# A change to a kernel

A Trainium2 kernel in raw Bass for eight cores. Each change is traced through the code before it is run; then its result is given, and at the end why.

## The inputs

From the reference program:

~~~python
D_MODEL = 1024
BATCH = 8
SEQ = 2048
DEPTH = 1
MEM_LEN = 256
ATT_HEADS = 8
ATT_KV_HEADS = 2
ATT_HEAD_DIM = 64
ATT_WIDTH = ATT_HEADS * ATT_HEAD_DIM
ATT_KV_WIDTH = ATT_KV_HEADS * ATT_HEAD_DIM
WINDOW = 128
ATT_BLOCK = 128
ROPE_THETA = 500000.0
ROPE_DIM = ATT_HEAD_DIM // 4
HG_HEADS = 4
HG_DIM = 128
HG_WIDTH = HG_HEADS * HG_DIM
HG_CHUNK = 64
MIX_WIDTH = ATT_WIDTH + HG_WIDTH
IN_COLS = ATT_WIDTH + 2 * ATT_KV_WIDTH + 4 * HG_WIDTH
X_HEADS = 4
X_HEAD_DIM = D_MODEL // X_HEADS
FFN_HIDDEN = -(-8 * D_MODEL // (3 * 256)) * 256
RMS_EPS = 1e-6
def setup_inputs(seed: int = 0) -> dict:
    key = jax.random.key(seed)
    ks = jax.random.split(key, 20)
    f32 = jnp.float32
    def w(k, shape, fan_in):
        return jax.random.normal(k, shape, f32) * (fan_in ** -0.5)
    def gain(k, shape):
        return 1.0 + 0.02 * jax.random.normal(k, shape, f32)
    x = jax.random.normal(ks[0], (BATCH, SEQ, D_MODEL), f32)
    mem = jax.random.normal(ks[1], (BATCH, MEM_LEN, D_MODEL), f32)
    offset = jax.random.randint(ks[2], (BATCH, 1), 0, 4096, dtype=jnp.int32)
    positions = offset + jnp.arange(SEQ, dtype=jnp.int32)[None, :]
    return {
        'x': x,
        'mem': mem,
        'positions': positions,
        'norm_mix': gain(ks[3], (DEPTH, D_MODEL)),
        'w_in': w(ks[4], (DEPTH, D_MODEL, IN_COLS), D_MODEL),
        'att_sinks': 0.5 * jax.random.normal(ks[5], (DEPTH, ATT_HEADS), f32),
        'att_out_gain': gain(ks[6], (DEPTH, ATT_WIDTH)),
        'hg_lb_logits': 0.5 * jax.random.normal(ks[7], (DEPTH + 1, HG_WIDTH), f32),
        'hg_out_gain': gain(ks[8], (DEPTH, HG_WIDTH)),
        'w_out': w(ks[9], (DEPTH, MIX_WIDTH, D_MODEL), MIX_WIDTH),
        'norm_xattn': gain(ks[10], (DEPTH, D_MODEL)),
        'norm_mem': gain(ks[11], (DEPTH, D_MODEL)),
        'w_xq': w(ks[12], (DEPTH, D_MODEL, D_MODEL), D_MODEL),
        'w_xkv': w(ks[13], (DEPTH, D_MODEL, 2 * D_MODEL), D_MODEL),
        'w_xo': w(ks[14], (DEPTH, D_MODEL, D_MODEL), D_MODEL),
        'norm_ffn': gain(ks[15], (DEPTH, D_MODEL)),
        'w_gate_up': w(ks[16], (DEPTH, D_MODEL, 2 * FFN_HIDDEN), D_MODEL),
        'w_down': w(ks[17], (DEPTH, FFN_HIDDEN, D_MODEL), FFN_HIDDEN),
        'norm_final': gain(ks[18], (D_MODEL,)),
    }
~~~

## The kernel

This version passes the check below. Parts that the changes do not touch are left out, as marked.

~~~python
import numpy as np
import concourse.bass as bass
import concourse.mybir as mybir
from concourse.bass_utils import run_bass_kernel_spmd
F32 = mybir.dt.float32
BF16 = mybir.dt.bfloat16
I32 = mybir.dt.int32
AF = mybir.ActivationFunctionType
ALU = mybir.AluOpType
S = 2048
DM = 1024
G = 512
# ... lines 13 to 51 left out
    def tick(self, key=None):
        self.n += 1
        if key is not None:
            self.log[key] = self.n
        return self.sem, self.step
    def at(self, key):
        return self.sem, self.log.get(key, 0) * self.step
# ... lines 59 to 62 left out
        self.before = None
# ... lines 64 to 67 left out
    def take(self, key, after=None):
        after, self.before = after or self.before, key
        return self._event(("back", after))
    def fill(self, key, tally):
        self.log["full", key] = (tally.name, tally.n)
    def back(self, key, tally):
        self.log["back", key] = (tally.name, tally.n)
    def full(self, key):
        return self._event(("full", key))
# ... lines 77 to 82 left out
O_QKV = 143360
O_HG = 151552
O_HTF = O_HG + 16384
O_TAIL = O_HTF + 32768 + 1536
NSLOT = 22
RING0 = 16
def _alloc(nc):
    M = Mem()
    M.xT = nc.dram_tensor("xT", [DM, S], F32, kind="ExternalInput").ap()
    M.memT = nc.dram_tensor("memT", [DM, MEM], F32, kind="ExternalInput").ap()
    M.pos = nc.dram_tensor("pos", [128, S], I32, kind="ExternalInput").ap()
    M.wu = nc.dram_tensor("wu", [NU, 128, 1024], F32, kind="ExternalInput").ap()
    M.prm = nc.dram_tensor("prm", [128, NPRM], F32, kind="ExternalInput").ap()
    M.cst = nc.dram_tensor("cst", [128, 6 * 128], F32, kind="ExternalInput").ap()
    M.yT = nc.dram_tensor("yT", [DM, S], F32, kind="ExternalOutput").ap()
    M.kvs = nc.dram_tensor("kvs", [128, 16 * MEM], BF16).ap()
    M.yv = M.yT.rearrange("(c p) t -> p c t", p=128)
    M.xv = M.xT.rearrange("(c p) t -> p c t", p=128)
    M.mv = M.memT.rearrange("(c p) t -> p c t", p=128)
    base = (nc.sbuf_base + 63) // 64 * 64
    def at(name, off, shape, dt):
        return nc.alloc_sbuf_tensor_at(name, shape, dt, offset=base + off)
# ... lines 105 to 115 left out
    M.X = [at("X%d" % g, O_X + 16384 * g, [128, 8, G], F32) for g in range(NGRP)]
    M.W = at("W", O_W, [128, NSLOT, 1024], BF16)
    M.H1 = [at("H1%d" % i, O_H1 + 8192 * i, [128, 8, G], BF16) for i in range(2)]
    M.ATT = [at("ATT%d" % i, O_MIX + 4096 * i, [128, 4, G], BF16) for i in range(2)]
    M.REC = [at("REC%d" % i, O_MIX + 8192 + 4096 * i, [128, 4, G], BF16) for i in range(2)]
    M.QA = at("QA", O_QKV, [128, 4, G], BF16)
    M.KA = at("KA", O_QKV + 4096, [128, 2, G], BF16)
    M.VA = at("VA", O_QKV + 6144, [128, 8, 128], BF16)
    new = run(O_X + 3 * 16384, O_W)
    M.COS = new("COS", [128, G], F32)
    M.SIN = new("SIN", [128, G], F32)
    M.T1 = new("T1", [128, G], F32)
    M.T2 = new("T2", [128, G], F32)
    M.PT = [new("PT%d" % i, [128, G], BF16) for i in range(4)]
    M.E = [new("E%d" % i, [128, G], BF16) for i in range(2)]
    M.QC = [new("QC%d" % i, [128, G], BF16) for i in range(2)]
    new = run(O_HG, nc.sbuf_usable_end - base)
    M.TH = [new("TH%d" % i, [128, G], F32) for i in range(2)]
    M.SQ = [new("SQ%d" % i, [128, G], F32) for i in range(2)]
    M.LG = [new("LG%d" % i, [128, G], F32) for i in range(2)]
    M.EN = [new("EN%d" % i, [128, G], F32) for i in range(2)]
    M.RO = [new("RO%d" % i, [128, G], F32) for i in range(2)]
    M.SG = [new("SG%d" % i, [128, G], F32) for i in range(2)]
    M.VR = [new("VR%d" % i, [128, G], BF16) for i in range(2)]
    M.QT = [new("QT%d" % i, [128, G], BF16) for i in range(2)]
    M.KT = [new("KT%d" % i, [128, G], BF16) for i in range(2)]
    M.KD = [new("KD%d" % i, [128, G], BF16) for i in range(2)]
    M.ST = [new("ST%d" % i, [128, 128], F32) for i in range(4)]
    M.SC = [new("SC%d" % i, [128, 128], F32) for i in range(4)]
    M.SGB = [new("SGB%d" % i, [128, 7, 128], BF16) for i in range(2)]
    M.SGC = [new("SGC%d" % i, [128, 128], BF16) for i in range(4)]
    M.AT = [new("AT%d" % i, [128, 2, G], F32) for i in range(2)]
    M.RA = new("RA", [128, 256], F32)
    assert 2 * O_HTF == 2 * O_HG + 32768
    new = run(O_TAIL, nc.sbuf_usable_end - base)
    M.DEN = new("DEN", [128, G], F32)
    M.NQ = [new("NQ%d" % i, [128, G], BF16) for i in range(2)]
    M.NR = new("NR", [128, G], F32)
    M.CB = new("CB", [128, 6, 128], BF16)
    M.PRM = new("PRM", [128, NPRM], F32)
    M.RST = new("RST", [128, G], BF16)
    M.LBT = new("LBT", [128, 20], F32)
    M.ES = new("ES", [128, 4], F32)
    M.EB = new("EB", [128, 4], F32)
    M.AQ = at("AQ", O_HG + 7 * 2048, [128, 2, G], BF16)
    M.MEMX = at("MEMX", O_X, [128, 8, MEM], F32)
    M.KV = at("KV", O_X, [128, 16, MEM], BF16)
    M.MN = at("MN", O_X + 8192, [128, 8, MEM], BF16)
    M.MQ = at("MQ", O_X + 12288, [128, 8, MEM], BF16)
    M.XVT = at("XVT", O_MIX, [128, 8, MEM], BF16)
    M.XW = at("XW", O_QKV, [128, 2, 1024], BF16)
    M.XE = [[at("XE%d%d" % (i, k), O_QKV + 4096 + 2048 * i + 1024 * k, [128, G], BF16) for k in range(2)] for i in range(2)]
    M.XO = [at("XO%d" % i, O_HG + 8192 * i, [128, 8, G], BF16) for i in range(2)]
    M.HTF = [at("HTF%d" % g, O_HTF + 8192 * g, [128, 8, G], BF16) for g in range(NGRP)]
    M.HID = at("HID", O_H1, [128, 8, S], BF16)
# ... lines 171 to 177 stand in the diff
    M.IDENT = M.CB[:, 0, :]
    M.ONES = M.CB[:, 1, :]
    M.PSW = M.CB[:, 2, :]
    M.MCUR = M.CB[:, 3, :]
    M.MPREV = M.CB[:, 4, :]
    M.MBLK = M.CB[:, 5, :]
    return M
KIND = {"f": 0, "q": 1, "v": 2, "g": 3}
NHALF = 8
# ... lines 187 to 195 stand in the diff
    v = [("hv", 2 * hi), ("hv", 2 * hi + 1)]
    if hi == 7:
        xa, wo = [("xa", p) for p in range(8)], [("wout", 2, m) for m in range(4)]
        return [v[0], xa[0], [wo[0], xa[1]], v[1], xa[2], [wo[1], xa[3]], xa[4], [wo[2], xa[5]], xa[6], [wo[3], xa[7]]]
    if hi == 0:
        return [None, None, None, None, v[0], None, None, v[1], None, None]
    if hi == 2:
        kv = [("kv", p) for p in range(8)]
        return [kv[0], v[0], kv[1], kv[2], kv[3], v[1], kv[4], kv[5], kv[6], kv[7]]
    if k == 0:
        return [("wout", g - 2, m) for m in range(8)] + v
    q = [(x, g + 1) for x in QKV]
    return v + q[0:3] + [None] + q[3:7]
def works(hi, s):
    work = slots(hi)[s]
    return work if isinstance(work, list) else [work] if work else []
def ring_units(hi):
    lst = []
    for s in range(10):
        for work in works(hi, s):
            if work[0] == "kv":
                lst += [("kv", 2 * work[1] + k) for k in range(2)]
            elif work[0] == "xa":
                lst += [("xq", work[1] + k) for k in range(2 if work[1] % 2 == 0 else 0)]
            elif work[0] != "hv":
                lst.append(work)
    return lst
def _ring():
    lst = [(x, 0) for x in QKV[0:6]]
    for hi in range(NHALF):
        lst += ring_units(hi)
    return lst + [("wout", 2, m) for m in range(4, 8)] + [("xo", u) for u in range(6)] + [("wout", 3, m) for m in range(8)]
# ... lines 228 to 230 left out
def slot_of(key):
# ... lines 232 to 234 left out
    if key in (("xo", 6), ("xo", 7)):
        return NSLOT + key[1] - 6
    if key == ("q3", 0):
        return slot_of(("hg", "g", 3))
    if key in RINGPOS:
        return RINGPOS[key]
    return (RING0 + key[1]) % NSLOT
def held(s):
    return ("hg", {v: k for k, v in KIND.items()}[s // 2 % 4], 2 * (s // 8) + s % 2)
def unit_of(key):
    kind = key[0]
    if kind == "hg":
        return U_HG + 4 * key[2] + {"f": 0, "q": 1, "g": 2, "v": 3}[key[1]]
    if kind in QKV:
        return {"k": U_KA, "v": U_VA, "qr": U_QR, "q0": U_QA, "q1": U_QA + 1, "q2": U_QA + 2, "q3": U_QA + 3}[kind]
    return {"wout": U_WO, "kv": U_KV, "xq": U_XQ, "xo": U_XO, "ffn": U_FFN}[kind] + key[-1]
class Plan:
    def __init__(self, nc, book):
        self.T = {}
        for name in (
            "none",
            "pe_sum", "pe_proj", "pe_att", "pe_hg",
            "act_sq", "act_r", "act_copy", "act_exp", "act_gate", "act_sin", "act_set",
            "dve_h", "dve_x", "dve_rope", "dve_ang", "dve_mask", "dve_mix", "dve_scan", "dve_state", "dve_copy", "dve_set",
            "dve_gate", "dve_sq", "pool_state", "pool_sq",
        ):
            self.T[name] = Tally(nc, name, book)
        for name in ["in_prm", "in_cst", "in_pos", "in_mem", "out_y", "in_kr", "in_qr0", "in_qr1", "in_qr2", "in_qr3", "out_kv", "in_xk", "in_xv"] + ["in_x0%d" % c for c in range(8)] + ["in_x%s%d" % (s, k) for s in ("1", "0r", "2", "3s", "2r", "3") for k in range(2)]:
            self.T[name] = Tally(nc, name, book, 16)
        for i in range(NSLOT + 2):
            self.T["w%d" % i] = Tally(nc, "w%d" % i, book, 16)
        def bufs(name, n):
            return [Buf("%s%d" % (name, i), book, self.T) for i in range(n)]
        self.ps = bufs("ps", 8)
# ... lines 269 to 275 stand in the diff
        self.vr, self.qt, self.kt, self.kd = bufs("vr", 2), bufs("qt", 2), bufs("kt", 2), bufs("kd", 2)
        self.pt, self.e, self.qc = bufs("pt", 4), bufs("e", 2), bufs("qc", 1)[0]
        self.at, self.ra, self.den = bufs("at", 2), bufs("ra", 1)[0], bufs("den", 1)[0]
        self.att, self.rec = bufs("att", 2), bufs("rec", 2)
        self.qa, self.ka, self.va = bufs("qa", 1)[0], bufs("ka", 2), bufs("va", 2)
# ... lines 281 to 287 stand in the diff
        for b in self.bufs:
            b.before = None
    def dense(self, key):
        self.bank[key] = self.turn
        self.turn = (self.turn + 1) % 3
        return self.bank[key]
def swa_combos(n):
    return [(kt, gg) for kt in ([1] if n == 0 else [0, 1]) for gg in range(2)]
def hg_bank(i):
    return 5 - i % 2
def hg_obank(i):
    return 5 + i % 2
def hg_sbank(i):
    return 3 + 2 * (i % 2)
def _ffn_order(t):
    n = len(THIRDS[t])
    if t == 0:
        return [(0, 0), (0, 1), (0, 2), (1, 0), (1, 1), (1, 2), (0, 3), (1, 3)] + [(jj, g) for jj in range(2, n) for g in range(NGRP)]
    return [(jj, g) for jj in range(n) for g in range(NGRP)]
FIN = [(0, 0, G), (1, 0, G), (2, 0, G), (3, 0, G // 2), (3, G // 2, G // 2)]
FFN_ORDER = [_ffn_order(t) for t in range(3)]
FFN_BASE = [0, 24, 46]
def pe_program(nc, M, P):
    pe, T, PS = nc.tensor, P.T, P.ps
    ONES, IDENT, PSW = M.ONES, M.IDENT, M.PSW
    seen = set()
    def weight(key):
        s = slot_of(key)
        pe.wait_ge(*P.w[s].full(key))
        return M.W[:, s, :] if s < NSLOT else M.XW[:, s - NSLOT, :]
    def done(key, tally="pe_proj"):
        P.w[slot_of(key)].back(key, T[tally])
    def one_sum(tag, g, c, nq):
        b = c % nq
        pe.wait_ge(*P.nq[b].full((tag, g, c)))
        if c == 0:
            pe.wait_ge(*PS[3].take((tag, g)))
        pe.matmul(M.PS[3][:, :], lhsT=ONES, rhs=M.NQ[b][:, :], start=c == 0, stop=c == 7).then_inc(*T["pe_sum"].tick())
        P.nq[b].back((tag, g, c), T["pe_sum"])
        if c == 7:
            PS[3].fill((tag, g), T["pe_sum"])
    def sums(tag, g, nq):
        for c in range(8):
            one_sum(tag, g, c, nq)
    def half_sums(hi, cs):
        if hi in SUMS:
            tag, g = SUMS[hi]
# ... lines 335 to 351 stand in the diff
        pb = P.dense(key)
        for c in range(8):
            if (tag, g) not in seen:
                pe.wait_ge(*T["dve_h"].at((tag, c, g)))
            if c == 0:
                pe.wait_ge(*PS[pb].take(key))
            mm = pe.matmul(M.PS[pb][:, :], lhsT=w[:, c * 128:(c + 1) * 128], rhs=h[:, c, :], start=c == 0, stop=c == 7)
        seen.add((tag, g))
        mm.then_inc(*T["pe_proj"].tick(key))
        PS[pb].fill(key, T["pe_proj"])
    def proj_tokens(wkey, key, g):
        w = weight(wkey)
        pb = P.dense(key)
        h = M.H1[g % 2]
        pe.wait_ge(*PS[pb].take(key))
        for tt in range(4):
            for c in range(8):
                mm = pe.matmul(M.PS[pb][:, tt * 128:(tt + 1) * 128], lhsT=h[:, c, tt * 128:(tt + 1) * 128], rhs=w[:, c * 128:(c + 1) * 128],
                               start=c == 0, stop=c == 7)
        mm.then_inc(*T["pe_proj"].tick(key))
        PS[pb].fill(key, T["pe_proj"])
    def hg(kind, i):
        g, hd = divmod(i, 4)
        wkey = ("hg", kind, hd)
        if kind == "v":
            proj_tokens(wkey, ("h" + kind, i), g)
        else:
            proj(wkey, ("h" + kind, i), "n1", g, M.H1[g % 2])
        if g == NGRP - 1:
            done(wkey)
# ... lines 382 to 407 left out
    def wout(g, m):
        def full(c):
            if m > 0:
                return []
            return [T["dve_mix"].at(("att", c, g))] if c < 4 else [T["dve_mix"].at(("rec", 4 * g + c - 4))]
        proj_add(("wout", g, m), ("wout", g, m), lambda c: M.ATT[g % 2][:, c, :] if c < 4 else M.REC[g % 2][:, c - 4, :], full, 8)
        done(("wout", g, m))
        if m == 7:
            P.att[g % 2].back(g, T["pe_proj"])
            P.rec[g % 2].back(g, T["pe_proj"])
    def mem_sums():
        pe.wait_ge(*T["pool_sq"].at("mem"))
        pe.wait_ge(*PS[3].take(("mem", 0)))
        for c in range(8):
            mm = pe.matmul(M.PS[3][:, 0:MEM], lhsT=ONES, rhs=M.MQ[:, c, :], start=c == 0, stop=c == 7)
        mm.then_inc(*T["pe_sum"].tick())
        PS[3].fill(("mem", 0), T["pe_sum"])
# ... lines 425 to 437 left out
    def xa(p):
# ... lines 439 to 441 left out
        w = [weight(("xq", 2 * h + k)) for k in range(2)]
# ... lines 443 to 453 left out
        if part == 1:
            for k in range(2):
                done(("xq", 2 * h + k))
# ... lines 457 to 459 left out
    def xb(h):
        if h == 0:
            pe.wait_ge(*T["in_xv"].at(0))
        w = [weight(("xo", 2 * h + k)) for k in range(2)]
# ... lines 464 to 471 left out
        for k in range(2):
            done(("xo", 2 * h + k))
    def xo(g, m):
        key = ("xo", g, m)
# ... lines 476 to 480 left out
        for c in range(8):
            if m == 0:
                pe.wait_ge(*T["dve_mix"].at(("xo", g, c)))
# ... lines 484 to 488 left out
        if m == 7:
            P.xo[g % 2].back(g, T["pe_proj"])
# ... lines 491 to 493 left out
    def slot(hi, s):
        for work in works(hi, s):
            if work[0] == "hv":
                hg("v", work[1])
            elif work[0] == "wout":
                wout(*work[1:])
            elif work[0] == "kv":
                kv(work[1])
            elif work[0] == "xa":
# ... lines 503 to 562 left out
    def hg_SS(i):
# ... lines 564 to 566 left out
        pe.matmul(M.PS[sb][:, :], lhsT=ONES, rhs=M.KD[j][:, :], start=True, stop=True).then_inc(*T["pe_hg"].tick())
        PS[sb].fill(("ss", i), T["pe_hg"])
        P.kd[j].back(("o2", i), T["pe_hg"])
    def swa_sc(n, part):
# ... lines 571 to 584 left out
        if part == 1 and j == 0 and g > 0:
            P.ka[(g - 1) % 2].back(g - 1, T["pe_att"])
        if part == 1 and j == 3:
            P.qa.back(g, T["pe_att"])
    def swa_av(n):
        g, j = divmod(n, 4)
        if j == 0:
            pe.wait_ge(*P.va[g % 2].full(g))
# ... lines 593 to 602 left out
        if j == 0 and g > 0:
            P.va[(g - 1) % 2].back(g - 1, T["pe_att"])
        pe.wait_ge(*PS[7].take(("den", n)))
        for idx, (kt, gg) in enumerate(combos):
            mm = pe.matmul(M.PS[7][gg * 64:(gg + 1) * 64, :], lhsT=ONES[:, 0:64], rhs=M.PT[idx][:, :], start=idx // 2 == 0, stop=idx // 2 == last)
# ... lines 608 to 611 left out
    def att_sum(hp):
        pe.wait_ge(*PS[3].take(("att", hp)))
        pe.wait_ge(*P.en[1].full(("aq", hp)))
        for b in range(2):
            for hh in range(4):
                mm = pe.matmul(M.PS[3][:, b * 128:(b + 1) * 128], lhsT=ONES, rhs=M.AQ[:, b, hh * 128:(hh + 1) * 128], start=hh == 0, stop=hh == 3)
        mm.then_inc(*T["pe_att"].tick())
        PS[3].fill(("att", hp), T["pe_att"])
        P.en[1].back(("aq", hp), T["pe_att"])
    def half(hi):
        a, b, c, d = 2 * hi, 2 * hi + 1, 2 * hi - 2, 2 * hi - 1
        n0, n1 = 2 * hi, 2 * hi + 1
# ... lines 624 to 650 left out
        swa_sc(n0, 0)
# ... lines 652 to 655 left out
        swa_sc(n0, 1)
# ... lines 657 to 660 left out
        swa_av(n0)
# ... lines 662 to 673 left out
    def x_scores(n):
# ... lines 675 to 677 left out
        for kt in range(2):
# ... lines 679 to 681 left out
            for c in range(8):
                if ("n2", g) not in seen:
                    pe.wait_ge(*T["dve_h"].at(("n2", c, g)))
# ... lines 685 to 688 left out
            seen.add(("n2", g))
            mm.then_inc(*T["pe_proj"].tick(key))
            PS[pb].fill(key, T["pe_proj"])
        if h == 3:
            P.h1[g % 2].back(("n2", g), T["pe_proj"])
# ... lines 694 to 696 left out
    def x_den(n):
        pe.wait_ge(*P.xt[n % 2].full(n))
        pe.wait_ge(*PS[3].take(("xd", n)))
        pe.matmul(M.PS[3][:, :], lhsT=ONES, rhs=M.XT[n % 2][:, :], start=True, stop=True).then_inc(*T["pe_att"].tick())
        P.xt[n % 2].back(n, T["pe_att"])
        PS[3].fill(("xd", n), T["pe_att"])
    def x_fill(n, k):
        g, h = ITEMS[n]
        if g == 0:
            wout(3, 2 * h + k)
        else:
            xo(g - 1, 2 * h + k)
    pe.wait_ge(*T["in_cst"].at(0))
    sums("n1", 0, 4)
    for x in QKV:
        qkv(x, 0)
        if x == "v":
            swap("k", 0)
        if x == "q0":
            swap("qr", 0)
    for hi in range(NHALF):
        half(hi)
    hg("g", 14)
    hg_T(14)
    wout(2, 4)
    wout(2, 5)
    hg_U(14)
    hg_A(14)
    wout(2, 6)
    hg_T(15)
    wout(2, 7)
    hg_A(15)
    hg("g", 15)
    x_scores(0)
    hg_U(15)
    hg_O(14)
    xb(0)
    hg_O(15)
    xb(1)
    att_sum(7)
    hg_SS(14)
    xb(2)
    hg_SS(15)
    xb(3)
# ... lines 741 to 746 stand in the diff
        if n in XSUMS:
            x_sum(*XSUMS[n])
    for m in range(8):
        xo(3, m)
        if m == 5:
            x_sum("n3", 2)
    def down(t, m, g, nj):
        wkey = ("ffn", FFN_BASE[t] + 2 * nj + m)
        proj_add(wkey, ("hid", t, m, g), lambda c: M.HID[:, c, g * G:(g + 1) * G], lambda c: [T["dve_mix"].at(("hid", t, c, g))] if m == 0 else [], nj)
        if g == NGRP - 1:
            done(wkey)
    def fin_down(p, m):
        g, t0, n = FIN[p]
        wkey, key = ("ffn", FFN_BASE[2] + 2 * len(THIRDS[2]) + m), ("fin", p, m)
        w = weight(wkey)
        pb = P.dense(key)
        for c in range(len(THIRDS[2])):
            if m == 0:
                pe.wait_ge(*T["dve_mix"].at(("hid", 2, c, g)))
            if c == 0:
                pe.wait_ge(*PS[pb].take(key))
            mm = pe.matmul(M.PS[pb][:, 0:n], lhsT=w[:, c * 128:(c + 1) * 128], rhs=M.HID[:, c, g * G + t0:g * G + t0 + n], start=c == 0, stop=c == len(THIRDS[2]) - 1)
        mm.then_inc(*T["pe_proj"].tick(key))
        PS[pb].fill(key, T["pe_proj"])
        if p == len(FIN) - 1:
            done(wkey)
    def fin_sums(p, cs):
        n = FIN[p][2]
        for c in cs:
            pe.wait_ge(*P.fq[c].full((p, c)))
            if c == 0:
                pe.wait_ge(*PS[3].take(("fin", p)))
            pe.matmul(M.PS[3][:, 0:n], lhsT=ONES, rhs=M.FQ[c][:, 0:n], start=c == 0, stop=c == 7).then_inc(*T["pe_sum"].tick())
            P.fq[c].back((p, c), T["pe_sum"])
            if c == 7:
                PS[3].fill(("fin", p), T["pe_sum"])
    pair = 0
    for t, J in enumerate(THIRDS):
        last_jj = [max(i for i, (x, _) in enumerate(FFN_ORDER[t]) if x == jj) for jj in range(len(J))]
        for k, (jj, g) in enumerate(FFN_ORDER[t]):
            for r in range(2):
# ... lines 788 to 790 left out
                for c in range(8):
                    if t == 0 and jj == 0 and r == 0:
                        pe.wait_ge(*T["dve_h"].at(("n3", c, g)))
# ... lines 794 to 801 left out
            if t == 0 and (jj, g) == (0, 2):
                x_sum("n3", 3)
# ... lines 804 to 817 left out
def act_program(nc, M, P):
    act, T, PS = nc.scalar, P.T, P.ps
    def root(key, pb, buf, dst, ncol, inv_n, after=None):
# ... lines 821 to 827 left out
    def square(tag, g, c, nq, src, ready, ncol=G, after=None):
        b = c % nq
        act.wait_ge(*ready)
        act.wait_ge(*P.nq[b].take((tag, g, c), after))
        act.activation(out=M.NQ[b][:, 0:ncol], in_=src, func=AF.Square).then_inc(*T["act_sq"].tick((tag, g, c)))
        P.nq[b].fill((tag, g, c), T["act_sq"])
# ... lines 834 to 837 left out
    def half_squares(hi, cs):
# ... lines 839 to 841 left out
        for c in cs:
            if tag == "n1":
                square(tag, g, c, 2, M.X[min(g, 2)][:, c, :], x_ready(g, c))
            else:
                square(tag, g, c, 2, M.X[g][:, c, :], T["dve_x"].at(("wout", g, c)))
    def copy_out(dst, key, pcols=G, src=None):
# ... lines 848 to 851 left out
    def qc_copy(x, g):
        pb = P.bank[x, g]
        if x in ("q0", "q1", "q2", "q3"):
            if x == "q0":
                act.wait_ge(*P.qa.take(g))
            copy_out(M.QA[:, int(x[1]), :], (x, g))
            return
        if x == "k":
            act.wait_ge(*P.ka[g % 2].take(g, g - 2))
# ... lines 861 to 867 left out
    def va_copy(g):
        act.wait_ge(*P.va[g % 2].take(g, g - 2))
        copy_out(M.VA[:, 4 * (g % 2):4 * (g % 2) + 4, :].rearrange("p a b -> p (a b)"), ("v", g))
        P.va[g % 2].fill(g, T["act_copy"])
# ... lines 872 to 917 left out
    def hg_o2(i):
# ... lines 919 to 921 left out
        act.activation(out=M.KD[j][:, :], in_=M.PS[xb][:, :], func=AF.Square).then_inc(*T["act_sq"].tick(("o2", i)))
        P.kd[j].fill(("o2", i), T["act_sq"])
# ... lines 924 to 942 left out
    def att_sq(hp):
        act.wait_ge(*P.at[hp % 2].full(hp))
        act.wait_ge(*P.en[1].take(("aq", hp)))
        act.activation(out=M.AQ[:, :, :], in_=M.AT[hp % 2][:, :, :], func=AF.Square).then_inc(*T["act_sq"].tick())
        P.en[1].fill(("aq", hp), T["act_sq"])
    def att_root(hp):
        root(("att", hp), 3, P.ra, M.RA, 256, 1.0 / 512)
    def norm_root(tag, g):
        root((tag, g), 3, P.nr, M.NR, MEM if tag == "mem" else G, 1.0 / DM)
    def slot(hi, s):
        for work in works(hi, s):
            if work[0] == "hv":
                hg_v(work[1])
            elif work[0] == "v":
                va_copy(work[1])
            elif work[0] == "kv":
                kv_copy(work[1])
            elif work[0] == "xa":
                xa_copy(work[1])
            elif work[0] != "wout":
                qc_copy(*work)
    def kv_copy(p):
        if p % 2 == 0:
            copy_out(M.KV[:, 2 * p:2 * p + 2, :].rearrange("p a b -> p (a b)"), ("kv", p))
    def xa_copy(p):
        h, b = p // 2, 2 * (p % 2)
        s = ASLOT[2 * b]
        if h == 0:
            for k in range(2):
                act.wait_ge(*P.w[s + k].take("a", held(s + k)))
        pb = P.bank["xa", h, b]
        act.wait_ge(*PS[pb].full(("xa", h, b)))
        act.copy(out=M.W[:, s:s + 2, h * MEM:(h + 1) * MEM], in_=M.PS[pb][:, :].rearrange("p (a b) -> p a b", a=2)).then_inc(*T["act_copy"].tick(("xa", h, b)))
        PS[pb].back(("xa", h, b), T["act_copy"])
    def xb_copy(h):
        for b in (0, 2):
# ... lines 979 to 992 stand in the diff
            act.wait_ge(*PS[pb].full(("xs", n, kt)))
            act.wait_ge(*P.xe[2 * (n % 2) + kt].take(n))
            act.activation(out=M.XE[n % 2][kt][:, :], in_=M.PS[pb][:, :], func=AF.Exp, scale=1.0 / 16).then_inc(*T["act_exp"].tick())
            PS[pb].back(("xs", n, kt), T["act_exp"])
            P.xe[2 * (n % 2) + kt].fill(n, T["act_exp"])
    def half(hi):
        a, b, c, d = 2 * hi, 2 * hi + 1, 2 * hi - 2, 2 * hi - 1
        n0, n1 = 2 * hi, 2 * hi + 1
        half_squares(hi, [0, 1])
        if hi > 0:
            hg_kdt(c)
        hg_tanh(a)
        hg_tanh(b)
        half_squares(hi, [2])
        hg_key(a)
        hg_silu("q", a)
        half_squares(hi, [3])
        if hi > 0:
            hg_kdt(d)
        hg_key(b)
        hg_silu("q", b)
        half_squares(hi, [4, 5])
        if hi > 0:
            hg_silu("g", c)
            half_squares(hi, [6, 7])
            att_sq(hi - 1)
            hg_silu("g", d)
        if hi == 1:
            norm_root(*SUMS[hi])
            hg_o2(c)
# ... lines 1023 to 1032 left out
        if hi in SUMS and hi != 1:
            norm_root(*SUMS[hi])
        slot(hi, 2)
        swa_exp(n0, 0)
        slot(hi, 3)
        hg_exp(a)
        swa_exp(n0, 1)
# ... lines 1040 to 1043 left out
        swa_den(n0)
# ... lines 1045 to 1053 left out
        if hi == 1:
            norm_root("mem", 0)
        swa_den(n1)
        slot(hi, 8)
        slot(hi, 9)
    act.wait_ge(*T["dve_set"].at("lb"))
    act.activation(out=M.LBT[:, 0:4], in_=M.LBT[:, 0:4], func=AF.Tanh, scale=0.5).then_inc(*T["act_set"].tick("lb"))
    act.activation(out=M.ES[:, :], in_=M.PRM[:, 58:62], func=AF.Exp).then_inc(*T["act_set"].tick("es"))
    act.activation(out=M.NR[:, 0:1], in_=M.PRM[:, 0:1], func=AF.Ln, scale=0.0, bias=1.0).then_inc(*T["act_set"].tick())
    for c in range(8):
        square("n1", 0, c, 4, M.X[0][:, c, :], x_ready(0, c))
    norm_root("n1", 0)
    sin_tables(0)
    for x in QKV:
        if x == "v":
            va_copy(0)
        else:
            qc_copy(x, 0)
    act.wait_ge(*T["dve_set"].at("lbt"))
    for hi in range(NHALF):
        half(hi)
    hg_silu("g", 14)
    hg_kdt(14)
    hg_kdt(15)
    att_sq(7)
    hg_silu("g", 15)
    x_exp(0)
    hg_o2(14)
    xb_copy(0)
    hg_o2(15)
    xb_copy(1)
    att_root(7)
    xb_copy(2)
    hg_root(14)
# ... lines 1088 to 1096 stand in the diff
        act.activation(out=M.DEN[:, :], in_=M.PS[3][:, :], func=AF.Ln).then_inc(*T["act_r"].tick(("lnx", n)))
        PS[3].back(("xd", n), T["act_r"])
# ... lines 1099 to 1115 stand in the diff
            pa = 4 + 2 * (pair % 2)
            act.wait_ge(*PS[pa].full((t, jj, g)))
            act.wait_ge(*P.gs[pair % 2].take((t, jj, g)))
            act.activation(out=M.GS[pair % 2][:, :], in_=M.PS[pa][:, :], func=AF.Silu).then_inc(*T["act_gate"].tick())
            PS[pa].back((t, jj, g), T["act_gate"])
            P.gs[pair % 2].fill((t, jj, g), T["act_gate"])
            pair += 1
            if t == 0 and (jj, g) == (0, 2):
                norm_root("n3", 3)
    def fin_squares(p, cs):
        g, t0, n = FIN[p]
        for c in cs:
            act.wait_ge(*T["dve_x"].at(("fin", p, c)))
            act.wait_ge(*P.fq[c].take((p, c)))
            act.activation(out=M.FQ[c][:, 0:n], in_=M.X[g][:, c, t0:t0 + n], func=AF.Square).then_inc(*T["act_sq"].tick())
            P.fq[c].fill((p, c), T["act_sq"])
    def fin_root(p):
        root(("fin", p), 3, P.nr, M.NR, FIN[p][2], 1.0 / DM)
    for p in range(len(FIN)):
        fin_squares(p, range(2))
        if p > 0:
            fin_root(p - 1)
        fin_squares(p, range(2, 8))
    fin_root(len(FIN) - 1)
def dve_program(nc, M, P):
    dve, T, PS = nc.vector, P.T, P.ps
    GCOL = {"n1": 0, "n2": 8, "mem": 16, "n3": 24, "fin": 32}
    def scaled(tag, g, cs, src, dst, ncol=G):
        if cs[0] == 0:
            dve.wait_ge(*P.nr.full((tag, g)))
        for c in cs:
# ... lines 1147 to 1149 left out
        if cs[-1] == 7:
            P.nr.back((tag, g), T["dve_h"])
    ALL = list(range(8))
    def half_norm(hi, cs):
# ... lines 1154 to 1156 left out
        if cs[0] == 0:
            dve.wait_ge(*P.h1[g % 2].take((tag, g)))
        scaled(tag, g, cs, M.X[min(g, 2)], M.H1[g % 2])
    def evict(dst, key, src=None):
# ... lines 1161 to 1179 left out
    def tables(g, step):
# ... lines 1181 to 1184 left out
        elif step == 1:
            dve.wait_ge(*t.at((g, 0)))
            dve.tensor_scalar(out=a, in0=a, scalar1=M.PRM[:, 56:57], scalar2=None, op0=ALU.mult).then_inc(*t.tick((g, 1)))
        elif step == 2:
            dve.wait_ge(*t.at((g, 1)))
            dve.tensor_copy(out=posi, in_=a).then_inc(*t.tick((g, 2)))
        elif step == 3:
            dve.wait_ge(*t.at((g, 2)))
            dve.tensor_copy(out=M.SIN[:, :], in_=posi).then_inc(*t.tick((g, 3)))
        elif step == 4:
            dve.wait_ge(*t.at((g, 3)))
            dve.tensor_tensor(out=M.SIN[:, :], in0=a, in1=M.SIN[:, :], op=ALU.subtract).then_inc(*t.tick((g, 4)))
            dve.tensor_scalar(out=a, in0=a, scalar1=0.25, scalar2=None, op0=ALU.add).then_inc(*t.tick((g, 5)))
        elif step == 5:
            dve.wait_ge(*t.at((g, 5)))
            dve.tensor_copy(out=posi, in_=a).then_inc(*t.tick((g, 6)))
        elif step == 6:
# ... lines 1202 to 1206 left out
    def rope(x, g):
# ... lines 1208 to 1220 left out
        dve.tensor_tensor(out=M.QC[1 if x == "k" else 0][:, :], in0=M.T1[:, :], in1=M.T2[:, :], op=ALU.add).then_inc(*t.tick((x, g)))
    def add_x(key, g, m):
        pb = P.bank[key]
        dve.wait_ge(*PS[pb].full(key))
        dve.tensor_tensor(out=M.X[g][:, m, :], in0=M.PS[pb][:, :], in1=M.X[g][:, m, :], op=ALU.add).then_inc(*T["dve_x"].tick(key))
        PS[pb].back(key, T["dve_x"])
    def wout(g, m):
# ... lines 1228 to 1230 left out
        pb = P.bank["wout", g, m]
        dve.wait_ge(*PS[pb].full(("wout", g, m)))
        dve.tensor_tensor(out=M.X[g][:, m, :], in0=M.PS[pb][:, :], in1=M.X[g][:, m, :], op=ALU.add).then_inc(*T["dve_x"].tick(("wout", g, m)))
        PS[pb].back(("wout", g, m), T["dve_x"])
# ... lines 1235 to 1241 left out
    def hg_rec(i, c0, c1):
        t, j, hd = T["dve_state"], i % 2, i % 4
        for c in range(c0, c1):
# ... lines 1245 to 1253 left out
            elif c >= 4:
                dve.wait_ge(*T["pool_state"].at((i, c - 4)))
            elif c == 0:
                dve.wait_ge(*T["pool_state"].at((i - 1, 6)))
            dve.scalar_tensor_tensor(out=dst[:, :], in0=src[:, :], scalar=decay,
                                     in1=M.PS[6 + c % 2][:, (c // 2) * 128:(c // 2 + 1) * 128], op0=ALU.mult, op1=ALU.add).then_inc(*t.tick((i, c)))
# ... lines 1260 to 1263 left out
    def hg_og(i):
        j, xb, hd = i % 2, hg_obank(i), i % 4
        dve.wait_ge(*T["act_sq"].at(("o2", i)))
        dve.wait_ge(*P.sg[j].full(i))
        dve.scalar_tensor_tensor(out=M.SG[j][:, :], in0=M.PS[xb][:, :], scalar=M.PRM[:, 44 + hd:45 + hd], in1=M.SG[j][:, :],
                                 op0=ALU.mult, op1=ALU.mult).then_inc(*T["dve_mix"].tick(("og", i)))
        PS[xb].back(("o", i), T["dve_mix"])
    def hg_out(i):
        g, hd = divmod(i, 4)
        j, t = i % 2, T["dve_mix"]
        dve.wait_ge(*P.ro[j].full(("ss", i)))
        dve.wait_ge(*t.at(("og", i)))
        if hd == 0:
            dve.wait_ge(*P.rec[g % 2].take(g))
        dve.tensor_tensor(out=M.REC[g % 2][:, hd, :], in0=M.SG[j][:, :], in1=M.RO[j][:, :], op=ALU.mult).then_inc(*t.tick(("rec", i)))
# ... lines 1279 to 1292 left out
    def hg_scan(i):
        j = i % 2
        dve.wait_ge(*T["act_gate"].at(("ln", i)))
        dve.tensor_tensor_scan(out=M.LG[j][:, :], data0=M.RST[:, :], data1=M.LG[j][:, :], initial=0.0, op0=ALU.mult,
                               op1=ALU.add).then_inc(*T["dve_scan"].tick(("b", i)))
# ... lines 1298 to 1307 left out
    def swa_att(n):
# ... lines 1309 to 1312 left out
        dve.tensor_tensor(out=M.AT[hp % 2][:, b, :], in0=M.PS[6][:, :], in1=M.DEN[:, :], op=ALU.mult).then_inc(*T["dve_mix"].tick(("at", n)))
        PS[6].back(("so", n), T["dve_mix"])
        P.den.back(n, T["dve_mix"])
        P.at[hp % 2].fill(hp, T["dve_mix"])
    def att_scale(hp, hh):
        g, k = divmod(hp, 2)
        if hh == 0:
            dve.wait_ge(*P.ra.full(("att", hp)))
            if k == 0:
                dve.wait_ge(*P.att[g % 2].take(g))
        dve.scalar_tensor_tensor(out=M.ATT[g % 2][:, hh, 256 * k:256 * (k + 1)].rearrange("p (a b) -> p a b", a=2),
                                 in0=M.AT[hp % 2][:, :, hh * 128:(hh + 1) * 128], scalar=M.PRM[:, 40 + hh:41 + hh],
                                 in1=M.RA[:, :].rearrange("p (a b) -> p a b", a=2), op0=ALU.mult, op1=ALU.mult).then_inc(*T["dve_mix"].tick(("att", hh, g)))
        if hh == 3:
            P.at[hp % 2].back(hp, T["dve_mix"])
            P.ra.back(("att", hp), T["dve_mix"])
    def slot(hi, s):
        for work in works(hi, s):
            if work[0] == "wout":
                wout(*work[1:])
            elif work[0] == "kv":
                kv_copy(work[1])
            elif work[0] == "xa":
# ... lines 1336 to 1340 left out
    def half(hi):
        a, b, c, d = 2 * hi, 2 * hi + 1, 2 * hi - 2, 2 * hi - 1
        n0, n1 = 2 * hi, 2 * hi + 1
        if hi > 0:
# ... lines 1345 to 1354 left out
            if hi == 1:
                half_norm(hi, ALL[0:4])
            hg_og(c)
            if hi == 1:
                half_norm(hi, ALL[4:8])
# ... lines 1360 to 1366 left out
        swa_mask(n0, 0)
        slot(hi, 3)
        slot_rope(hi, 2)
        swa_mask(n0, 1)
        hg_gate(a)
        slot(hi, 4)
        if hi != 1:
            half_norm(hi, ALL[0:2])
# ... lines 1375 to 1378 left out
        if hi != 1:
            half_norm(hi, ALL[2:4])
        swa_att(n0)
        swa_mask(n1, 1)
        slot(hi, 6)
        if hi != 1:
            half_norm(hi, ALL[4:6])
# ... lines 1386 to 1390 left out
        if hi != 1:
            half_norm(hi, ALL[6:8])
# ... lines 1393 to 1395 left out
        if hi == 1:
            scaled("mem", 0, ALL, M.MEMX, M.MN, MEM)
# ... lines 1398 to 1402 left out
    dve.memset(M.RST[:, :], 1.0).then_inc(*T["dve_set"].tick("one"))
    dve.wait_ge(*T["dve_set"].at("one"))
    dve.memset(M.RST[:, :].rearrange("p (c s) -> p c s", s=64)[:, :, 0], 0.0).then_inc(*T["dve_set"].tick("rst"))
    dve.wait_ge(*T["act_set"].at("lb"))
    for k, (s1, s2) in enumerate([(0.25, -0.25), (-0.25, 0.25)]):
        dve.tensor_scalar(out=M.LBT[:, 4 * k + 4:4 * k + 8], in0=M.LBT[:, 0:4], scalar1=s1, scalar2=s2, op0=ALU.mult, op1=ALU.add).then_inc(*T["dve_set"].tick("lbt"))
# ... lines 1409 to 1412 left out
    for c in ALL:
        dve.wait_ge(*T["in_x0%d" % c].at(0))
    scaled("n1", 0, ALL, M.X[0], M.H1[0])
# ... lines 1416 to 1421 left out
    wout(2, 4)
    wout(2, 5)
    hg_am(14)
    hg_rec(14, 0, 8)
    wout(2, 6)
    wout(2, 7)
# ... lines 1428 to 1432 left out
    xb_copy(0)
    hg_og(15)
    xb_copy(1)
    for hh in range(4):
        att_scale(7, hh)
    xb_copy(2)
    hg_out(14)
    xb_copy(3)
    hg_out(15)
    def x_fill(n, k):
        g, h = ITEMS[n]
        if g == 0:
            wout(3, 2 * h + k)
        else:
            add_x(("xo", g - 1, 2 * h + k), g - 1, 2 * h + k)
    def x_mul(n):
        g, h = ITEMS[n]
        dve.wait_ge(*P.den.full(("xd", n)))
        if h == 0:
            if n == 0:
                dve.wait_ge(*T["dve_mix"].at(("rec", 15)))
            dve.wait_ge(*P.xo[g % 2].take(g))
        for kt in range(2):
            dve.wait_ge(*P.xe[2 * (n % 2) + kt].full(n))
            dve.tensor_tensor(out=M.XO[g % 2][:, 2 * h + kt, :], in0=M.XE[n % 2][kt][:, :], in1=M.DEN[:, :], op=ALU.mult).then_inc(*T["dve_mix"].tick(("xo", g, 2 * h + kt)))
            P.xe[2 * (n % 2) + kt].back(n, T["dve_mix"])
        P.den.back(("xd", n), T["dve_mix"])
    def x_add(n):
        for kt in range(2):
            dve.wait_ge(*P.xe[2 * (n % 2) + kt].full(n))
# ... lines 1463 to 1512 stand in the diff
            pa = 4 + 2 * (pair % 2)
            dve.wait_ge(*PS[pa + 1].full((t, jj, g)))
            dve.wait_ge(*P.gs[pair % 2].full((t, jj, g)))
            if k == 0:
                dve.wait_ge(*T["pe_proj"].at(("xs", NIT - 1, 1) if t == 0 else ("hid", t - 1, 7, 3)))
            dve.tensor_tensor(out=M.HID[:, jj, g * G:(g + 1) * G], in0=M.PS[pa + 1][:, :], in1=M.GS[pair % 2][:, :],
                              op=ALU.mult).then_inc(*T["dve_mix"].tick(("hid", t, jj, g)))
            PS[pa + 1].back((t, jj, g), T["dve_mix"])
# ... lines 1521 to 1527 stand in the diff
            for m in range(8):
                for g in range(NGRP):
                    add_x(("hid", t, m, g), g, m)
    def fin_add(p, m):
        g, t0, n = FIN[p]
        key = ("fin", p, m)
        pb = P.bank[key]
        dve.wait_ge(*PS[pb].full(key))
        x = M.X[g][:, m, t0:t0 + n]
        dve.tensor_tensor(out=x, in0=M.PS[pb][:, 0:n], in1=x, op=ALU.add).then_inc(*T["dve_x"].tick(key))
        PS[pb].back(key, T["dve_x"])
    def fin_scaled(p, cs):
        g, t0, n = FIN[p]
        if cs[0] == 0:
            dve.wait_ge(*P.nr.full(("fin", p)))
        for c in cs:
            x = M.X[g][:, c, t0:t0 + n]
            dve.scalar_tensor_tensor(out=x, in0=x, scalar=M.PRM[:, GCOL["fin"] + c:GCOL["fin"] + c + 1], in1=M.NR[:, 0:n],
                                     op0=ALU.mult, op1=ALU.mult).then_inc(*T["dve_h"].tick(("fin", c, p)))
        if cs[-1] == 7:
            P.nr.back(("fin", p), T["dve_h"])
    for p in range(len(FIN)):
        for m in range(8):
            fin_add(p, m)
            if p >= 1 and m >= 4:
                fin_scaled(p - 1, ALL[2 * m - 8:2 * m - 6])
    fin_scaled(len(FIN) - 1, ALL)
def pool_program(nc, M, P):
    pool, T = nc.gpsimd, P.T
    def load(key, after=None):
# ... lines 1558 to 1560 left out
        dst = M.W[:, s, 0:n] if s < NSLOT else M.XW[:, s - NSLOT, 0:n]
# ... lines 1562 to 1586 left out
        for key in lst[0:6]:
# ... lines 1588 to 1591 left out
        for key in lst[6:8]:
# ... lines 1593 to 1598 left out
        for key in lst[8:]:
# ... lines 1600 to 1609 left out
    for m in range(4, 8):
        load(("wout", 2, m))
    for u in range(2):
        load(("xo", u))
    pool.wait_ge(*P.qa.take("xw", 3))
    for u in (6, 7):
        load(("xo", u))
    hg_states(14)
    for u in range(2, 6):
        load(("xo", u))
    hg_states(15)
    for m in range(8):
        load(("wout", 3, m))
    for v in range(6):
        load(("ffn", v))
    for v in range(6, len(FFN_UNITS)):
        s = slot_of(("ffn", v))
        load(("ffn", v), None if v >= NSLOT else "a" if s in ASLOT else "b")
def sp_program(nc, M, P):
    sp, T = nc.sync, P.T
    def x_load(name, g, src, k):
        sp.dma_start(out=M.X[g][:, 4 * k:4 * k + 4, :], in_=M.xv[:, 4 * k:4 * k + 4, src * G:(src + 1) * G]).then_inc(*T["in_x%s%d" % (name, k)].tick(0))
# ... lines 1632 to 1641 left out
    for c in range(8):
        sp.dma_start(out=M.X[0][:, c, :], in_=M.xT[c * 128:(c + 1) * 128, 0:G]).then_inc(*T["in_x0%d" % c].tick(0))
# ... lines 1644 to 1677 left out
    sp.wait_ge(*P.att[0].take("xv", 2))
    sp.dma_start(out=M.XVT[:, :, :].rearrange("p a b -> p (a b)"), in_=M.kvs[:, 2048:4096]).then_inc(*T["in_xv"].tick(0))
    for p, (g, t0, nt) in enumerate(FIN):
        n = 4 if nt == G else 2
        for k in range(0, 8, n):
            sp.wait_ge(*T["dve_h"].at(("fin", k + n - 1, p)))
            sp.dma_start(out=M.yv[:, k:k + n, g * G + t0:g * G + t0 + nt], in_=M.X[g][:, k:k + n, t0:t0 + nt]).then_inc(*T["out_y"].tick("all"))
# ... lines 1685 to 1687 left out
    M = _alloc(nc)
    P = Plan(nc, book)
# ... lines 1690 to 1702 left out
def _build_units(inp):
# ... lines 1704 to 1738 left out
    for i, (kind, t, idx) in enumerate(FFN_UNITS):
# ... lines 1740 to 1742 left out
        elif kind == "up":
# ... lines 1744 to 1813 left out
~~~

## The check

Each version is built for the chip and then run in the instruction-level simulator with its race detector on. The run must end, and the outputs must be finite and agree with the reference within bounds. A version can fail by a data race, a semaphore race, a deadlock, NaN or inf, wrong values, a read of memory that it has not written, or a refusal by the build. The simulator fills memory that was never written with NaN and refuses most reads of bytes that still belong to an earlier tile.

## Change 1, to the kernel above

~~~diff
--- before.py
+++ after.py
@@ -171,7 +171,7 @@
     M.GS = [at("GS%d" % i, O_QKV + 4096 + 2048 * i, [128, G], F32) for i in range(2)]
     M.NQ += [at("NQ%d" % (2 + i), O_TAIL - 2048 + 1024 * i, [128, G], BF16) for i in range(2)]
     M.XT = [at("XT%d" % i, O_TAIL - 2048 + 1024 * i, [128, G], BF16) for i in range(2)]
-    M.XQ = at("XQ", O_QKV, [128, 4, G], BF16)
+    M.XQ = [at("XQ0", O_QKV, [128, 4, G], BF16), at("XQ1", O_HTF + 3 * 8192, [128, 4, G], BF16)]
     M.FQ = [at("FQ%d" % c, O_HTF + 1024 * c, [128, G], BF16) for c in range(8)]
     M.PS = [nc.alloc_psum_tensor("PS%d" % i, [128, G], F32) for i in range(8)]
     M.PST = M.PS[4][:, :].bitcast(BF16)
@@ -187,9 +187,9 @@
 ITEMS = [(g, h) for g in range(NGRP) for h in range(4)]
 NIT = len(ITEMS)
 SUMS = {1: ("n1", 1), 2: ("n1", 2), 4: ("n1", 3), 7: ("n2", 0)}
-XSUMS = {1: ("n2", 1), 4: ("n2", 2), 7: ("n2", 3), 10: ("n3", 0), 14: ("n3", 1)}
-XNORM = {2: ("n2", 1), 5: ("n2", 2), 8: ("n2", 3), 11: ("n3", 0), 15: ("n3", 1)}
-XSQ = {n0 + q: (tag, g, q) for tag, g, n0 in (("n2", 1, 0), ("n2", 2, 2), ("n2", 3, 5), ("n3", 0, 8), ("n3", 1, 12)) for q in range(2)}
+XSUMS = {4: ("n2", 2), 7: ("n2", 3), 10: ("n3", 0), 14: ("n3", 1)}
+XNORM = {5: ("n2", 2), 8: ("n2", 3), 11: ("n3", 0), 15: ("n3", 1)}
+XSQ = {0: ("n2", 1), 3: ("n2", 2), 6: ("n2", 3), 9: ("n3", 0), 13: ("n3", 1)}
 QKV = ["k", "v", "qr", "q0", "q1", "q2", "q3"]
 def slots(hi):
     g, k = divmod(hi, 2)
@@ -269,7 +269,7 @@
         self.w = bufs("w", NSLOT + 2)
         self.h1 = bufs("h1", 2)
         self.nq = bufs("nq", 4)
-        self.xq, self.xt = bufs("xq", 1)[0], bufs("xt", 2)
+        self.xq, self.xt = bufs("xq", 2), bufs("xt", 2)
         self.nr = bufs("nr", 1)[0]
         self.th, self.sq, self.lg, self.en = bufs("th", 2), bufs("sq", 2), bufs("lg", 2), bufs("en", 2)
         self.ro, self.sg, self.fq = bufs("ro", 2), bufs("sg", 2), bufs("fq", 8)
@@ -281,7 +281,7 @@
         self.xe, self.xo, self.gs = bufs("xe", 4), bufs("xo", 2), bufs("gs", 2)
         self.bufs = (self.ps + self.w + self.h1 + self.nq + [self.nr] + self.th + self.sq + self.lg + self.en + self.ro + self.sg + self.fq
                      + self.vr + self.qt + self.kt + self.kd + self.pt + self.e + [self.qc] + self.at + [self.ra, self.den]
-                     + self.att + self.rec + [self.qa] + self.ka + self.va + self.xe + self.xo + self.gs + [self.xq] + self.xt)
+                     + self.att + self.rec + [self.qa] + self.ka + self.va + self.xe + self.xo + self.gs + self.xq + self.xt)
         self.bank = {}
         self.turn = 0
     def restart(self):
@@ -335,17 +335,10 @@
             for c in cs:
                 one_sum(tag, g, c, 2)
     def x_sum(tag, g):
-        early = (tag, g) == ("n2", 1)
         pe.wait_ge(*P.nq[0].full((tag, g, "x")))
         pe.wait_ge(*PS[3].take((tag, g)))
-        pe.matmul(M.PS[3][:, :], lhsT=ONES, rhs=M.NQ[0][:, :], start=True, stop=not early).then_inc(*T["pe_sum"].tick())
+        pe.matmul(M.PS[3][:, :], lhsT=ONES, rhs=M.NQ[0][:, :], start=True, stop=True).then_inc(*T["pe_sum"].tick())
         P.nq[0].back((tag, g, "x"), T["pe_sum"])
-        for c in range(4 if early else 0):
-            if c % 2 == 0:
-                pe.wait_ge(*T["act_sq"].at((tag, g, 1, c // 2)))
-            pe.matmul(M.PS[3][:, :], lhsT=ONES, rhs=M.XQ[:, c, :], start=False, stop=c == 3).then_inc(*T["pe_sum"].tick())
-        if early:
-            P.xq.back((tag, g, 1), T["pe_sum"])
         PS[3].fill((tag, g), T["pe_sum"])
     def proj(wkey, key, tag, g, h):
         w = weight(wkey)
@@ -741,6 +734,8 @@
     for n in range(NIT):
         if n + 1 < NIT:
             x_scores(n + 1)
+        if n == 1:
+            x_sum("n2", 1)
         x_fill(n, 0)
         x_den(n)
         x_fill(n, 1)
@@ -979,14 +974,18 @@
             s = BSLOT[2 * h + b // 2]
             act.wait_ge(*P.w[s].take("b", "xk" if h == 0 else held(s)))
             copy_out(M.W[:, s, 0:512], ("xb", h, b))
-    def x_square(tag, g, q, k):
-        c = 4 * q + 2 * k
-        act.wait_ge(*T["dve_x"].at(("wout" if tag == "n2" else "xo", g, c + 1)))
-        if k == 0:
-            act.wait_ge(*P.xq.take((tag, g, q)))
-        act.activation(out=M.XQ[:, 2 * k:2 * k + 2, :], in_=M.X[g][:, c:c + 2, :], func=AF.Square).then_inc(*T["act_sq"].tick((tag, g, q, k)))
-        if k == 1:
-            P.xq.fill((tag, g, q), T["act_sq"])
+    def x_square(tag, g, q):
+        for c in range(4 * q, 4 * q + 4, 2):
+            act.wait_ge(*T["dve_x"].at(("wout" if tag == "n2" else "xo", g, c + 1)))
+            if c == 4 * q:
+                act.wait_ge(*P.xq[q].take((tag, g)))
+                if (tag, g, q) == ("n2", 1, 0):
+                    for k in range(2):
+                        act.wait_ge(*P.w[NSLOT + k].take("xq", ("xo", 6 + k)))
+                elif (tag, g) == ("n2", 1):
+                    act.wait_ge(*T["dve_mix"].at(("att", 3, 3)))
+            act.activation(out=M.XQ[q][:, c % 4:c % 4 + 2, :], in_=M.X[g][:, c:c + 2, :], func=AF.Square).then_inc(*T["act_sq"].tick())
+        P.xq[q].fill((tag, g), T["act_sq"])
     def x_exp(n):
         for kt in range(2):
             pb = P.bank["xs", n, kt]
@@ -1088,9 +1087,14 @@
     xb_copy(3)
     hg_root(15)
     for n in range(NIT):
+        if n == 0:
+            for q in range(2):
+                x_square(*XSQ[n], q)
         if n + 1 < NIT:
             x_exp(n + 1)
-        if n in XSQ:
+        if n == 1:
+            norm_root("n2", 1)
+        if n in XSQ and n > 0:
             x_square(*XSQ[n], 0)
         act.wait_ge(*PS[3].full(("xd", n)))
         act.wait_ge(*P.den.take(("xd", n)))
@@ -1099,17 +1103,15 @@
         act.wait_ge(*T["act_r"].at(("lnx", n)))
         act.activation(out=M.DEN[:, :], in_=M.DEN[:, :], func=AF.Exp, scale=-1.0).then_inc(*T["act_r"].tick())
         P.den.fill(("xd", n), T["act_r"])
-        if n in XSQ:
+        if n in XSQ and n > 0:
             x_square(*XSQ[n], 1)
         if n in XSUMS:
             norm_root(*XSUMS[n])
     for q in range(2):
-        for k in range(2):
-            x_square("n3", 2, q, k)
+        x_square("n3", 2, q)
     norm_root("n3", 2)
     for q in range(2):
-        for k in range(2):
-            x_square("n3", 3, q, k)
+        x_square("n3", 3, q)
     pair = 0
     for t, J in enumerate(THIRDS):
         for jj, g in FFN_ORDER[t]:
@@ -1463,50 +1465,55 @@
         dve.wait_ge(*P.xt[n % 2].take(n))
         dve.tensor_tensor(out=M.XT[n % 2][:, :], in0=M.XE[n % 2][0][:, :], in1=M.XE[n % 2][1][:, :], op=ALU.add).then_inc(*T["dve_sq"].tick())
         P.xt[n % 2].fill(n, T["dve_sq"])
-    def x_four(tag, g, q):
-        t, key = T["dve_sq"], (tag, g, q)
-        if (tag, g, q) == ("n2", 1, 1):
-            return
-        dve.wait_ge(*P.xq.full(key))
-        dve.tensor_tensor(out=M.XQ[:, 0:2, :], in0=M.XQ[:, 0:2, :], in1=M.XQ[:, 2:4, :], op=ALU.add).then_inc(*t.tick((key, "two")))
-        dve.wait_ge(*t.at((key, "two")))
-        if q == 0:
-            dve.wait_ge(*P.nq[0].take((tag, g, "x"), ("n2", 0, 6) if (tag, g) == ("n2", 1) else None))
-        elif (tag, g) == ("n2", 2):
-            dve.wait_ge(*P.nq[1].take((tag, g, "x"), ("n2", 0, 7)))
-        dve.tensor_tensor(out=M.NQ[q][:, :], in0=M.XQ[:, 0, :], in1=M.XQ[:, 1, :], op=ALU.add).then_inc(*t.tick((key, "one")))
-        P.xq.back(key, t)
-        if q == 1:
-            dve.wait_ge(*t.at((key, "one")))
-            dve.tensor_tensor(out=M.NQ[0][:, :], in0=M.NQ[0][:, :], in1=M.NQ[1][:, :], op=ALU.add).then_inc(*t.tick())
+    def x_tree(tag, g):
+        t, key = T["dve_sq"], (tag, g)
+        for q in range(2):
+            dve.wait_ge(*P.xq[q].full(key))
+        dve.tensor_tensor(out=M.XQ[0][:, :, :], in0=M.XQ[0][:, :, :], in1=M.XQ[1][:, :, :], op=ALU.add).then_inc(*t.tick((key, 4)))
+        P.xq[1].back(key, t)
+        dve.wait_ge(*t.at((key, 4)))
+        dve.tensor_tensor(out=M.XQ[0][:, 0:2, :], in0=M.XQ[0][:, 0:2, :], in1=M.XQ[0][:, 2:4, :], op=ALU.add).then_inc(*t.tick((key, 2)))
+        dve.wait_ge(*t.at((key, 2)))
+        dve.wait_ge(*P.nq[0].take((tag, g, "x"), ("n2", 0, 6) if key == ("n2", 1) else None))
+        dve.tensor_tensor(out=M.NQ[0][:, :], in0=M.XQ[0][:, 0, :], in1=M.XQ[0][:, 1, :], op=ALU.add).then_inc(*t.tick())
+        P.xq[0].back(key, t)
         P.nq[0].fill((tag, g, "x"), t)
     def x_norm(n, cs):
         if n not in XNORM:
             return
-        tag, g = XNORM[n]
+        norm_chunks(*XNORM[n], cs)
+    def norm_chunks(tag, g, cs):
         dst = M.H1[g % 2] if tag == "n2" else M.HTF[g]
         if cs[0] == 0 and tag == "n2":
             dve.wait_ge(*P.h1[g % 2].take(("n2", g)))
         scaled(tag, g, cs, M.X[g], dst)
     for n in range(NIT):
         x_add(n)
+        if n == 2:
+            norm_chunks("n2", 1, ALL[2:4])
         x_norm(n, ALL[0:2])
         x_fill(n, 0)
+        if n == 0:
+            x_tree(*XSQ[n])
+        if n == 2:
+            norm_chunks("n2", 1, ALL[4:6])
         x_norm(n, ALL[2:4])
         x_mul(n)
+        if n == 2:
+            norm_chunks("n2", 1, ALL[6:8])
         x_norm(n, ALL[4:6])
         x_fill(n, 1)
+        if n == 1:
+            norm_chunks("n2", 1, ALL[0:2])
         x_norm(n, ALL[6:8])
-        if n in XSQ:
-            x_four(*XSQ[n])
+        if n in XSQ and n > 0:
+            x_tree(*XSQ[n])
     for m in range(8):
         add_x(("xo", 3, m), 3, m)
-        if m in (1, 3):
-            x_four("n3", 2, m // 2)
+        if m == 2:
+            x_tree("n3", 2)
         if m >= 6:
             scaled("n3", 2, ALL[4 * (m - 6):4 * (m - 5)], M.X[2], M.HTF[2])
-        if m == 6:
-            x_four("n3", 3, 0)
     pair = 0
     for t, J in enumerate(THIRDS):
         for k, (jj, g) in enumerate(FFN_ORDER[t]):
@@ -1521,7 +1528,7 @@
             P.gs[pair % 2].back((t, jj, g), T["dve_mix"])
             pair += 1
             if t == 0 and k == 0:
-                x_four("n3", 3, 1)
+                x_tree("n3", 3)
             if t == 0 and 2 <= k <= 5:
                 scaled("n3", 3, ALL[2 * (k - 2):2 * (k - 1)], M.X[3], M.HTF[3])
         if t < 2:
~~~

### Trace

1. Hunks in the diff's order.
 - `M.XQ` becomes two tiles of 4096 bytes: XQ0 at O_QKV, XQ1 at `O_HTF + 3 * 8192`.
 - `XSUMS`, `XNORM` and `XSQ` lose the early ("n2", 1) entries; `XSQ` is now one entry per group.
 - `self.xq` is two Bufs, concatenated into `self.bufs`.
 - `x_sum` on PE loses the direct matmuls over XQ; a call is added at n == 1.
 - ACT `x_square` covers one half of four chunks, with new waits; both halves of ("n2", 1) move ahead of `x_exp(1)`, and its root moves to n == 1.
 - DVE `x_four` becomes `x_tree`; `norm_chunks` for ("n2", 1) runs at n = 1 and 2; the tail calls move.

2. Who owns the bytes of XQ1? From O_HG: TH 0, SQ 4096, LG 8192, EN 12288, RO 16384, SG 20480, VR 24576, QT 26624, KT 28672, KD 30720, ST 32768, SC 34816, SGB 36864 (2 × 3584), SGC 40448 (4 × 256), AT 41472 (2 × 4096), RA 49664, end 50688, which equals O_TAIL. XQ1 is 16384 + 24576 = 40960 to 45056. It covers SGC[2], SGC[3] and most of AT[0] (41472 to 45568). AT[1] starts at 45568 and XT at 48640, so both stay clear.

3. Can the first XQ1 write meet a reader of AT[0]? AT[0] serves even hp, last hp = 6. Before the write, ACT does `act.wait_ge(*T["dve_mix"].at(("att", 3, 3)))`. That key is ticked for hp = 6 and again for hp = 7; the log keeps the later tick, at `att_scale(7, 3)`. `swa_att` and `att_scale(6, ...)` tick the same tally earlier on DVE, a strict FIFO. `att_sq(6)` on ACT fed the AQ sums and `att_root(6)`, on which `att_scale(6, 0)` waits. That wait closes AT[0].

4. Can it meet a reader of SGC[2] or SGC[3]? Those serve heads 2 and 3, hence probably `hg_O(14)` and `hg_O(15)` on PE. ACT runs `hg_o2(14)` and `hg_o2(15)` before the loop; each reads the output bank that hg_O fills, and its left-out lines hold that wait. Matmuls complete in program order by the Trainium skill's TensorE page, so the second covers the first. The Pool writes of SGC are left out; whether `hg_states(15)` writes a final carry there is not visible. The printed waits cover every visible use, with that residue.

5. XQ0 shares O_QKV with XW, holding weights ("xo", 6) and ("xo", 7). The first square now precedes `x_exp(1)`. The added `P.w[NSLOT + k].take("xq", ("xo", 6 + k))` resolves to the back event set by `done(("xo", 2 * h + k))` at h = 3, slots 22 and 23. PE issues xb(3) before its loop, and ACT reaches the wait after `xb_copy(3)`, so it is met. XE starts at O_QKV + 4096, clear of it, as do the GS tiles.

6. Does the early placement of the squares block something? At n = 0 ACT waits for wout(1, 7), xo 6 and 7, and att(3, 3). The last needs `att_root(7)`, earlier in ACT's order. wout(1, ...) was done in half 4. So x_exp(1) follows. DVE at n = 0: `x_add(0)` needs x_exp(0), `x_fill(0, 0)` needs wout(3, 0) on PE, then `x_tree` needs both halves full. PE at n = 0 issues x_scores(1), wout(3, 0), x_den(0), wout(3, 1); at n = 1 x_scores(2), then x_sum. x_sum needs the tree, which needs nothing after n = 0. No cycle.

7. PS[3] order. PE takes ("xd", 0), ("n2", 1), ("xd", 1). ACT gives back in the order Ln for xd 0, then at n = 1 x_exp(2), `norm_root("n2", 1)`, then Ln for xd 1. These agree. For n = 4 both have xd 4, ("n2", 2), xd 5. The sum is now one start/stop matmul, so no group stays open.

8. The tree, first trip: XQ0 += XQ1 over [128, 4, 512], tick, wait; XQ0[0:2] += XQ0[2:4], tick, wait; NQ[0] from the two rows. Each same-engine read-after-write has a semaphore wait, which the Trainium skill's VectorE page requires. `P.xq[1].back` follows the first add and `P.xq[0].back` the third. Both inputs and the output are SBUF bf16 over 128 partitions, exact overlap, legal. NQ[0] is taken after ("n2", 0, 6), the last even chunk with nq = 2, given back by `one_sum`; NQ[1] is no longer used here. Later takes follow the previous "x" key, given back by `x_sum`.

9. NR and H1 for ("n2", 1). ACT roots at n = 1. DVE takes H1[1] after ("n1", 3) and writes chunks 0:2 at the end of n = 1, then 2:4, 4:6 and 6:8 at n = 2; the last gives NR back. The next root is at n = 4 and takes NR after that. All eight dve_h ticks exist once. x_scores(4) runs at PE n = 3 and finds them. Item 2 is gone from XNORM, so no chunk is written twice.

10. Middle trips. ("n2", 2): squares at 3, tree at the end of 3, sum at 4, norm at 5. ("n2", 3): squares at 6 need wout(3, 7), added at n = 3. ("n3", 0): squares at 9 need xo(0, 7), added at n = 7. ("n3", 1): squares at 13 need xo(1, 7) from n = 11, norm at 15. Sums and norms trail the trees by one and two trips.

11. Tail. ("n3", 2): ACT squares after the loop; DVE trees after add m = 2; PE sums after m = 5; DVE scales at m = 6 and 7. ACT then squares ("n3", 3), needing xo(3, 1) up to xo(3, 7), all adds that DVE reaches without waiting on those squares. The m = 6 scale needs only root ("n3", 2), issued earlier on ACT.

12. XQ1 lies in HTF[3], chunks 0 to 3. Is it live when HTF[3] is written? The tree for ("n3", 3) runs at k = 0; PE sums after (0, 2), ACT roots, and only then does DVE `scaled` write HTF[3] at k = 2 to 5, through nr.full. The XQ1 read has finished by that chain. PE reads HTF[3] first at (0, 3), k = 6.

13. X[g] is read by the squares and later rewritten by `add_x`. The tree's wait on both fills precedes those adds on DVE, so the write cannot overtake the read. Values: the same eight bf16 squares are summed in bf16 pairs, then over partitions in fp32; the rounding resembles the removed tree.

14. No printed line shows a fault. The riskiest access is ACT's first XQ1 write over AT[0] and SGC[2..3]; the wait on ("att", 3, 3) and the earlier hg_o2(15) close it, with the left-out Pool lines as residual risk. A pass is forecast.

Verdict before the run: it passes the check (chance of passing: 82 in 100).

### Result

The version passed the check. It also gave the right result on a Trainium2 chip.

## Why change 1 passed

A near version failed with a data race:

~~~text
RaceCondition: Single-core race (core 0)
WRITE(XQ0_140) without proper synchronization with prior op READ(XW_122) which is PE instruction #2413, but this WRITE is only synchronized with PE instructions through #2412.
Prior Instruction I-3530 :  PE Matmult out=[dt.float32@PS0_set:[[512, 128], [1, 512]]] in=[dt.bfloat16@XW_122_set+512:[[2048, 128], [1, 512]], dt.bfloat16@XVT_121_set+1664:[[2048, 128], [1, 128]]] start_tensor_calc=True stop_tensor_calc=False tile_size=(128, 128) tile_position=(0, 0) 
[cut]
~~~

From that version to this one:

~~~diff
--- before.py
+++ after.py
@@ -980,4 +980,9 @@
             if c == 4 * q:
                 act.wait_ge(*P.xq[q].take((tag, g)))
+                if (tag, g, q) == ("n2", 1, 0):
+                    for k in range(2):
+                        act.wait_ge(*P.w[NSLOT + k].take("xq", ("xo", 6 + k)))
+                elif (tag, g) == ("n2", 1):
+                    act.wait_ge(*T["dve_mix"].at(("att", 3, 3)))
             act.activation(out=M.XQ[q][:, c % 4:c % 4 + 2, :], in_=M.X[g][:, c:c + 2, :], func=AF.Square).then_inc(*T["act_sq"].tick())
         P.xq[q].fill((tag, g), T["act_sq"])
~~~

The easiest place to break was `M.XQ[0]`. It starts at O_QKV, where `M.XW` holds ("xo", 6) and ("xo", 7), which xb(3) reads on PE. The first square used to follow `x_exp(1)`, whose wait on ("xs", 1, kt) needs x_scores(1), issued on PE after xb(3). The Trainium skill's TensorE page says matmuls complete in program order, so that wait covered the reads. The change moves both ("n2", 1) squares ahead of `x_exp(1)`.

The added `act.wait_ge(*P.w[NSLOT + k].take("xq", ("xo", 6 + k)))` replaces that cover with the counts recorded by `done(("xo", 2 * h + k))` at h = 3. The near version differs only by the added waits. Its message pairs WRITE(XQ0_140) with READ(XW_122), PE instruction #2413, while the write was ordered only through #2412.

The rule is the code's and the message's: a new name that another engine writes over live bytes needs a wait that reaches their last reader. The separate Buf `xq` knows nothing of `w`.

The `elif` wait on ("att", 3, 3) likewise orders XQ1 after the readers of AT[0]. A version lacking only that wait was not run.

The trace in hindsight. Step 5 decided it: it found XQ0 over XW and the wait that closes it, and the near run confirms that pair.

Three steps are false. Step 1: `XSQ` does not lose ("n2", 1), it keeps it as `0: ("n2", 1)`; and its root stood at n == 1 before the change too, since the old `XSUMS` had it there, and only moves up within that trip. Step 2: "SGB 36864 (2 × 3584)"; one SGB tile is 7 × 128 × 2 = 1792 bytes, so the pair takes 3584, and SGC at 40448 is still right. Step 6: "wout(1, ...) was done in half 4"; `("wout", g - 2, m)` with g = 3 and k = 0 gives half 6, and half 4 does wout(0, m). The squares still come later.

Step 3 does not depend on which of the two ticks the log keeps: the printed `tick` overwrites, and the earlier one, from `att_scale(6, 3)`, already comes from the last reader of AT[0]. Step 4 rests on left-out hg_O, hg_o2 and Pool lines. The pass settles the doubt over SGC for the simulator, and one correct chip run agrees.

To carry over. When an instruction that writes an aliased buffer moves ahead of a wait that used to cover it, list each earlier name on those bytes and find a wait reaching its last reader.
